# A change to a kernel

A Trainium2 kernel in raw Bass. Each change is traced through the code before it is run; then its result is given, and at the end why.

## The inputs

From the reference program:

~~~python
D_MODEL = 2048
BATCH = 1
SEQ = 256
DEPTH = 2
N_A_LAYERS = DEPTH // 2
N_B_LAYERS = DEPTH - N_A_LAYERS
Q_BLOCK = 128
ROPE_THETA = 10000.0
NORM_EPS = 1e-6
MLA_HEADS = 12
MLA_NOPE_DIM = 128
MLA_ROPE_DIM = 64
MLA_V_DIM = 128
Q_LORA_RANK = 512
KV_LORA_RANK = 512
DIFF_HEADS = 6
DIFF_HEAD_DIM = 128
DIFF_V_DIM = 2 * DIFF_HEAD_DIM
MEM_TOKENS = 256
MEM_HEADS = 4
MEM_HEAD_DIM = 128
D_FF = 5632
CONV_WIDTH = 3
A_IN_WIDTH = Q_LORA_RANK + KV_LORA_RANK + MLA_ROPE_DIM + MEM_HEADS * MEM_HEAD_DIM
B_IN_WIDTH = DIFF_HEADS * 2 * DIFF_HEAD_DIM + MEM_HEADS * MEM_HEAD_DIM
A_OUT_WIDTH = MLA_HEADS * MLA_V_DIM + MEM_HEADS * MEM_HEAD_DIM
B_OUT_WIDTH = DIFF_HEADS * DIFF_V_DIM + MEM_HEADS * MEM_HEAD_DIM
SHARED_KV_WIDTH = DIFF_HEADS * (2 * DIFF_HEAD_DIM + DIFF_V_DIM)
kernel_name = 'hybrid_mla_diffattn_yoco_convffn'
~~~

The reference program's inputs, by name, type and shape:

~~~text
x: float32 [1, 256, 2048]
mem: float32 [1, 256, 2048]
positions: int32 [1, 256]
a_attn_norm_pre: float32 [1, 2048]
a_w_in: float32 [1, 2048, 1600]
a_q_norm: float32 [1, 512]
a_w_uq: float32 [1, 512, 2304]
a_kv_norm: float32 [1, 512]
a_w_ukv: float32 [1, 512, 3072]
a_mem_norm: float32 [1, 2048]
a_w_mem_kv: float32 [1, 2048, 1024]
a_w_o: float32 [1, 2048, 2048]
a_attn_norm_post: float32 [1, 2048]
shared_kv_norm: float32 [2048]
shared_w_kv: float32 [2048, 3072]
b_attn_norm_pre: float32 [1, 2048]
b_w_in: float32 [1, 2048, 2048]
b_lambda_q1: float32 [1, 128]
b_lambda_k1: float32 [1, 128]
b_lambda_q2: float32 [1, 128]
b_lambda_k2: float32 [1, 128]
b_subln: float32 [1, 256]
b_mem_norm: float32 [1, 2048]
b_w_mem_kv: float32 [1, 2048, 1024]
b_w_o: float32 [1, 2048, 2048]
b_attn_norm_post: float32 [1, 2048]
ffn_norm_pre: float32 [2, 2048]
ffn_w_in: float32 [2, 2048, 11264]
ffn_conv_w: float32 [2, 3, 11264]
ffn_conv_b: float32 [2, 11264]
ffn_w_out: float32 [2, 5632, 2048]
ffn_norm_post: float32 [2, 2048]
~~~

## The kernel

This version passes the check below. Parts that the changes do not touch are left out, as marked.

~~~python
import math
from contextlib import ExitStack
import numpy as np
import concourse.bass as bass
from concourse import mybir
P = 128
F32 = mybir.dt.float32
F32R = mybir.dt.float32r
BF16 = mybir.dt.bfloat16
I32 = mybir.dt.int32
ALU = mybir.AluOpType
ACT = mybir.ActivationFunctionType
AX = mybir.AxisListType.X
S = 256
M = 256
TT = S // P
D = 2048
KC = D // P
AH, NOPE, RD = 12, 128, 64
# ... lines 20 to 27 left out
SCALE_A = float(NOPE + RD) ** -0.5
SCALE_B = float(HD) ** -0.5
NEG = -3.0e38
R = 4
# ... lines 32 to 59 left out
T_QPE, T_FFN0, T_KB, T_QB, T_FFN1 = 8, 11, 12, 13, 17
# ... lines 61 to 86 left out
PT_BANK_B, OUT_BANK_B = 4, 6
FREE_B = (5, 7)
def groups_before(phase, kind=None):
    return sum(n for k, n in GROUPS[:phase] if kind in (None, k))
def score_bank_a(t, j=0):
# ... lines 92 to 100 left out
def program(nc, x_in, mem_in, positions, inv_freq, w, vec, out):
    with ExitStack() as ctx:
        sem = lambda name: ctx.enter_context(nc.semaphore(name))
        base = 16512
        def at(name, shape, dt, offset):
            return nc.alloc_sbuf_tensor_at(name, shape, dt, offset=base + offset)
        KB = 1024
        X0, XT0, RING0, KVB0, H0, M0 = 0, 16 * KB, 48 * KB, 96 * KB, 104 * KB, 192 * KB
# ... lines 109 to 118 left out
        mT_hi = at("mT_hi", [P, KC, M], F32R, H0)
        mT_lo = at("mT_lo", [P, KC, M], F32R, H0 + 16 * KB)
        mem = at("mem", [P, 2, D], F32, H0 + 64 * KB)
        gain_rows = at("gain_rows", [P, P], F32, H0 + 80 * KB)
        conv_rows = at("conv_rows", [2 * FC, 2, 4, P], F32, H0 + 81 * KB)
        lam_rows = at("lam_rows", [P, 4, P], F32, H0 + 85 * KB)
        freq = at("freq", [P, 96], F32, H0 + 87 * KB)
# ... lines 126 to 128 left out
        latq_hi = at("latq_hi", [P, 4, S], F32R, H0)
        latq_lo = at("latq_lo", [P, 4, S], F32R, H0 + 4 * KB)
        latk_hi = at("latk_hi", [P, 4, S], F32R, H0 + 8 * KB)
        latk_lo = at("latk_lo", [P, 4, S], F32R, H0 + 12 * KB)
        lat = at("lat", [P, 2, TT, LORA], F32, H0 + 16 * KB)
        qnT = at("qnT", [P, AH, S], F32, H0 + 24 * KB)
        kT_a = at("kT_a", [P, AH, S], F32, H0 + 36 * KB)
        v_a = at("v_a", [P, TT, AH, P], F32, H0 + 48 * KB)
# ... lines 137 to 144 stand in the diff
        v_b = at("v_b", [P, TT, BH, VD], F32, H0 + 44 * KB)
        qT_b = at("qT_b", [P, 2 * BH, S], F32, H0 + 56 * KB)
        qmT_b = at("qmT_b", [P, MH, S], F32, H0 + 68 * KB)
        o_nat = at("o_nat", [P, BH, TT, VD], F32, H0 + 72 * KB)
        probs_d = at("probs_d", [P, 2, 2, 512], F32, XT0)
        pT_d = at("pT_d", [P, 2, 512], F32, XT0 + 8 * KB)
        unread_d = at("unread_d", [P, 4, VD], BF16, XT0 + 16 * KB)
        gain_ob = at("gain_ob", [P, D], F32, H0)
        probs = at("probs", [P, 2, 2, 512], F32, H0 + 12 * KB)
        pT = at("pT", [P, 2, 512], F32, H0 + 20 * KB)
        y_o = at("y_o", [P, TT, D], F32, H0 + 24 * KB)
        gain_o = at("gain_o", [P, D], F32, H0 + 80 * KB)
        hT_hi = at("hT_hi", [P, FC, S], F32R, H0)
        hT_lo = at("hT_lo", [P, FC, S], F32R, H0 + 44 * KB)
        u_gate = at("u_gate", [P, 4, S], F32, H0 + 84 * KB)
        u_value = at("u_value", [P, 4, S], F32, H0 + 40 * KB)
# ... lines 161 to 178 left out
        rstd = at("rstd", [P, TT], F32, m + 4544)
        rstd_mem = at("rstd_mem", [P, TT], F32, m + 4576)
        pos_i = at("pos_i", [P, TT], I32, m + 4544)
        pos_f = at("pos_f", [P, TT], F32, m + 4576)
        inv_sum = at("inv_sum", [P, BH, 4], F32, m + 4608)
# ... lines 184 to 189 stand in the diff
                a = a[:, :, 256:384] if rotary else a[:, :, 0:256]
                return a.rearrange("p c (h n) -> p c h n", h=2)
            a = a.rearrange("p c (h n) -> p c h n", h=2)
            return a[:, :, :, P:P + RD] if rotary else a[:, :, :, 0:P]
        def gain_row(s, c):
# ... lines 195 to 199 left out
        ps = ctx.enter_context(nc.psum_tensor("ps", [P, 8, 512], F32))
# ... lines 201 to 222 left out
        tr_ready = sem("tr_ready")
        tr_copied = sem("tr_copied")
# ... lines 225 to 229 left out
        std_ready = sem("std_ready")
        diag_ready = sem("diag_ready")
        x_piece = sem("x_piece")
        rstd_ready = sem("rstd_ready")
# ... lines 234 to 239 stand in the diff
        lam_exp = sem("lam_exp")
        s_ready = sem("s_ready")
        max_ready = sem("max_ready")
        e_ready = sem("e_ready")
# ... lines 244 to 258 left out
        ITEMS_A = []
        for m in range(MH):
            ITEMS_A += [("mem", m)] + [("mla", 3 * m + k) for k in range(3)]
        T0_B = len(ITEMS_A)
        def probs_b(t):
            return (probs_d if t < BH else probs)[:, t % 2]
        def pT_b(t):
            return (pT_d if t < BH else pT)[:, t % 2]
# ... lines 267 to 269 left out
        def _(sp):
            def load(s, src, per=0, i=None, width=1024):
                if s >= R:
                    sp.wait_ge(lo_ready, val(s - R + 1, per, i))
                dst = w_raw[:, s % R, 0:width]
                sp.dma_start(dst.rearrange("p (c n) -> p c n", c=src.shape[1]), src)\
                    .then_inc(w_landed[s % R], 16)
            def tile(s0, name, steps, n0, per=0, i=None, width=512, first=0):
                cols = slice(n0, n0 + width) if i is None else bass.ds(n0, width)
# ... lines 279 to 347 left out
        def _(pool):
# ... lines 349 to 361 left out
            pool.wait_ge(tr_copied, 4)
# ... lines 363 to 366 left out
            for k, (name, dst, step) in enumerate((("ffn_post0", gain_f, OUT0),
# ... lines 368 to 370 left out
                pool.dma_start(dst[:, :], vec[name].partition_broadcast(P)).then_inc(gain_landed, 16)
        @blk.tensor
        def _(pe):
# ... lines 374 to 377 left out
            def product(s0, steps, tile_no, xhi, xlo, parts, width=512, chunks=2, per=0, i=None,
# ... lines 379 to 386 left out
                for k, parts_now in turns:
# ... lines 388 to 395 left out
                    for c in range(chunks):
# ... lines 397 to 401 left out
                        for mode, bank, o0, on, tok, cols in parts_now:
                            dst = ps[:, bank if bank >= 4 else pair + bank, o0:o0 + on]
# ... lines 404 to 414 left out
                            for q, (st, mv) in enumerate(pairs):
                                mm = nc.tensor.matmul(dst, st, mv, start=first and q == 0,
                                                      stop=last and q == len(pairs) - 1,
                                                      skip_group_check=True)
# ... lines 419 to 477 left out
            done = {"C": 0, "N": 0}
            items_done = [0]
            def phase_free():
                if done["N"]:
                    pe.wait_ge(tr_lo, done["N"])
                if done["C"]:
                    pe.wait_ge(tr_copied, done["C"])
# ... lines 485 to 493 left out
            def latent_transpose(src, scaled_no):
                phase_free()
                pe.wait_ge(diag_ready, scaled_no)
                for g in range(2):
                    plain_transpose(src, g, range(TT)).then_inc(tr_ready, 1)
# ... lines 499 to 501 left out
            def token_row(diag_no):
                pe.wait_ge(diag_ready, diag_no)
                pe.wait_ge(consts_ready, 2)
                nc.tensor.matmul(ps[:, 4, 0:S], ones[:, :],
                                 diag[:, :, :].rearrange("p t n -> p (t n)"), start=True,
                                 stop=True, skip_group_check=True).then_inc(tr_ready, 1)
            def rope_transpose(bank, blocks, rope_no):
                pe.wait_ge(rope_ready, rope_no)
                for k, src in enumerate(blocks):
                    mm = nc.tensor.transpose(ps[:, bank, P * k:P * (k + 1)], src, ident[:, :])
                mm.then_inc(tr_ready, 1)
                done["C"] += 1
            rot = scratch[:, 0].rearrange("p a b -> p (a b)")
            def unrotated_transpose(bank, buffer, rows, raw_no):
                pe.wait_ge(raw_ready, raw_no)
                for t in range(TT):
                    mm = nc.tensor.transpose(ps[:, bank, P * t:P * t + rows],
                                             pe_raw[0:rows, buffer, P * t:P * (t + 1)],
                                             ident[0:rows, 0:rows])
                mm.then_inc(unrotated, 1)
            def attend_a():
                items, n = ITEMS_A, len(ITEMS_A)
                phase_free()
                def scores(t):
                    kind, h = items[t]
# ... lines 527 to 531 left out
                    b = score_bank_a(t)
                    for q in range(TT):
                        if kind == "mem":
                            mm = nc.tensor.matmul(ps[:, b, 256 * q:256 * q + M],
                                                  qmT_a[:, h, q * P:(q + 1) * P], kmT_a[:, h, :],
# ... lines 537 to 562 stand in the diff
                    else:
                        nc.tensor.matmul(dst[:, 0:S], v_a[:, 0, h, :], p[:, 0:S], start=True,
                                         stop=False, skip_group_check=True)
                        mm = nc.tensor.matmul(dst[:, P:S], v_a[:, 1, h, :], p[:, 2 * P:3 * P],
                                              start=False, stop=True, skip_group_check=True)
# ... lines 568 to 578 left out
            def causal(bank, q):
                return nc.tensor.matmul(ps[:, bank, P * 2 * q:P * 2 * q + P], ident_b[:, :],
                                        mask_b[:, :], start=False, stop=True,
                                        skip_group_check=True)
            def probs_transpose(kind, src, bank):
                if kind == "mem":
                    moves = [(256 * q + P * k, 256 * k + P * q) for q in range(2) for k in range(2)]
                else:
                    moves = [(0, 0), (P, P), (2 * P, 2 * P)]
                for a, b in moves:
                    mm = nc.tensor.transpose(ps[:, bank, b:b + P], src[:, a:a + P], ident[:, :])
                mm.then_inc(pT_ready, 1)
            def mem_output(dst, vm, h, p):
                for k in range(2):
                    mm = nc.tensor.matmul(dst[:, 0:S], vm[:, k, h, :], p[:, 256 * k:256 * k + S],
                                          start=k == 0, stop=k == 1)
                return mm
            def scores_b(t):
                if t in (1, 3, 4, 8, 9):
                    pe.wait_ge(e_ready, T0_B + (t - 1 if t >= 8 else t))
                if t in (0, 2):
                    pe.wait_ge(pair_act, BQ_T + 2 + t // 2)
                    pe.wait_ge(pair_dve, BQ_T + 2 + t // 2)
                    pe.wait_ge(tr_copied, c1 + 2 + t)
                if t == 4:
                    pe.wait_ge(tr_copied, c1 + 6)
# ... lines 605 to 608 left out
                if t < BH:
                    for j in range(2):
                        g, b = 2 * t + j, score_bank_b(t, j)
                        for q in range(TT):
                            nk = (q + 1) * P
                            nc.tensor.matmul(ps[:, b, P * q:P * q + nk],
                                             qT_b[:, g, q * P:(q + 1) * P], kT_b[:, g, 0:nk],
                                             start=q == 0, stop=False, skip_group_check=True)
                            mm = causal(b, q)
                else:
                    h, b = t - BH, score_bank_b(t, 0)
                    for q in range(TT):
                        mm = nc.tensor.matmul(ps[:, b, 256 * q:256 * q + M],
                                              qmT_b[:, h, q * P:(q + 1) * P], kmT_b[:, h, :],
                                              start=q == 0, stop=True, skip_group_check=True)
                mm.then_inc(s_ready, 1)
            def transposes_b(t):
                pe.wait_ge(p_ready, T0_B + t + 1)
                pe.wait_ge(pT_copied, T0_B + t)
                probs_transpose("diff" if t < BH else "mem", probs_b(t)[:, 0, :], PT_BANK_B)
            def outputs_b(t):
                pe.wait_ge(pT_copied, T0_B + t + 1)
                pe.wait_ge(o_lo, T0_B + t)
                p, dst = pT_b(t), ps[:, OUT_BANK_B, :]
                if t < BH:
                    nc.tensor.matmul(dst[:, 0:VD], p[:, 0:P], v_b[:, 0, t, :], start=True,
# ... lines 635 to 642 left out
            def sub_transpose(h, base_n):
# ... lines 644 to 651 left out
                mm.then_inc(tr_ready, 1)
            def keep_busy(n, bank=WARM_BANK, block=ident_b[:, :]):
                for _ in range(n):
                    nc.tensor.matmul(ps[:, bank, 0:P], block, block, start=True, stop=True,
                                     skip_group_check=True)
# ... lines 657 to 660 left out
            nc.tensor.transpose(ps[:, 3, 0:N_GAIN], gain_rows[0:N_GAIN, :],
                                ident[0:N_GAIN, 0:N_GAIN]).then_inc(tr_ready, 1)
            pe.wait_ge(consts_ready, 1)
            def mem_group(g):
# ... lines 665 to 667 left out
                plain_transpose(mem, g, range(TT)).then_inc(tr_ready, 1)
# ... lines 669 to 674 left out
            def conv_transposes(k):
                if k == DSTEPS // 2:
                    pe.wait_ge(conv_landed, 16)
                    pe.wait_ge(tr_lo, DSTEPS)
                    for layer in range(2):
# ... lines 680 to 683 left out
                        mm.then_inc(tr_ready, 1)
            def first_mem_tile():
                pair, begun = 2 * (MEMA_T % 2), set()
                def terms(k, c, x_part, w_part):
                    w = w_part[:, (MEMA + k) % R, 512 * c:512 * (c + 1)]
                    for mode, bank, o0, on, tok, cols in kv_parts():
                        a = x_part[:, 2 * k + c, tok]
                        st, mv = (a, cols(w)) if mode == "N" else (cols(w), a)
                        mm = nc.tensor.matmul(ps[:, pair + bank, o0:o0 + on], st, mv,
                                              start=bank not in begun, stop=False,
                                              skip_group_check=True)
                        begun.add(bank)
# ... lines 696 to 721 left out
            done["N"], done["C"] = DSTEPS, 4
# ... lines 723 to 727 left out
            def x_group(g):
                if g >= 4:
                    pe.wait_ge(tr_lo, base_n + g - 3)
                x_transpose(g, range(TT)).then_inc(tr_ready, 1)
# ... lines 732 to 735 left out
            kpe_parts = [("halves", 7, 0, 256, every, (lambda a: a[:, LORA:KVW + RD]))]
# ... lines 737 to 743 left out
            for j in range(6):
                product(UQ + j * LSTEPS, LSTEPS, UQ_T + j, latq_hi, latq_lo, uq_parts(), width=384,
                        after=lambda k: k == 0 and j > 0 and
                        unrotated_transpose(7, (j - 1) % 2, P, 1 + j))
                if j == 0:
                    phase_free()
# ... lines 750 to 761 stand in the diff
            def wide_product(s0, t0, steps, xhi, xlo, late=(), first_chunk=0):
                with pe.Fori(0, 2) as i:
                    for j in range(2):
                        product(s0 + j * steps, steps, t0 + j, xhi, xlo, n_parts(),
# ... lines 766 to 768 left out
            def ffn_in(s_in, t_in, pieces, diag_no):
# ... lines 770 to 776 left out
                for g in range(4):
                    if g % 2 == 0:
                        pe.wait_ge(x_piece, pieces + 3 + g // 2)
                    x_transpose(g, [1]).then_inc(tr_ready, 1)
# ... lines 781 to 783 left out
                done["C"] += 1
                tiles = lambda j, **kw: merged_product(s_in + j * DSTEPS, t_in + j, 4 * (j % 2), **kw)
                def between(k):
                    if k == 0:
                        pe.wait_ge(x_piece, pieces + len(FFN_PIECES))
                    if k < 4:
                        x_transpose(4 + k, range(TT)).then_inc(tr_ready, 1)
# ... lines 791 to 795 left out
                pe.wait_ge(tr_copied, done["C"])
# ... lines 797 to 807 left out
            def skv_transposes(k, part):
                if part == 1 and k == FSTEPS - 2:
                    phase_free()
                    pe.wait_ge(x_piece, PIECES_SKV + 1)
                    for g in range(4):
                        x_transpose(g, [0]).then_inc(tr_ready, 1)
# ... lines 814 to 819 left out
            def skv_first_tile():
                release(SKV_T)
                pair, started = 2 * (SKV_T % 2), set()
                def terms(k, t, x_part, w_part):
                    slot = (SKV + k) % R
                    for c in range(2):
                        mm = nc.tensor.matmul(ps[:, pair + t, :], x_part[:, 2 * k + c, tok_t[t]],
                                              w_part[:, slot, 512 * c:512 * (c + 1)],
                                              start=t not in started, stop=False,
                                              skip_group_check=True)
                        started.add(t)
                    return mm
                def x_group(g, tiles):
                    x_transpose(g, tiles).then_inc(tr_ready, 1)
# ... lines 834 to 874 left out
            for j in range(1, BH):
                skv_tile(j)
                if j >= 3:
                    pe.wait_ge(tr_copied, c0 + j - 2)
# ... lines 879 to 882 left out
            def rope_queries(rope_no):
                pe.wait_ge(tr_copied, c1 + 2 * (rope_no - 14))
# ... lines 885 to 889 left out
            pe.wait_ge(tr_copied, c0 + 4)
# ... lines 891 to 969 left out
        def _(act):
# ... lines 971 to 1012 left out
            def split_transposes(chunks, targets, following=None, start=3):
                for g in range(chunks // 2):
                    count["tr"] += 1
                    act.wait_ge(tr_ready, count["tr"])
# ... lines 1017 to 1024 left out
            def copy_transposed(dst, bank):
                count["tr"] += 1
                act.wait_ge(tr_ready, count["tr"])
                nc.scalar.activation(dst, ps[:, bank, 0:dst.free_size()], ACT.Copy)\
                    .then_inc(tr_copied, 1)
# ... lines 1030 to 1034 left out
            act.wait_ge(tr_copied, 1)
            def mem_hi(g):
                count["tr"] += 1
                act.wait_ge(tr_ready, count["tr"])
                nc.scalar.activation(mT_hi[:, 2 * g:2 * g + 2, :].rearrange("p c m -> p (c m)"),
                                     ps[:, 4 + g % 4, :], ACT.Copy).then_inc(tr_hi, 1)
# ... lines 1041 to 1053 left out
            copy_transposed(rstd_row[:, :], 4)
            def kv_epilogue(t, kT, heads, s_end):
                act.wait_ge(step_used, s_end)
                nc.scalar.activation(kT[:, heads, :].rearrange("p h s -> p (h s)"),
                                     ps[:, 2 * (t % 2), :], ACT.Copy).then_inc(pair_act, 1)
            def mem_v_epilogue(t, v, heads, s_end):
                act.wait_ge(step_used, s_end)
                for u in range(2):
                    a = nc.scalar.activation(v[:, u, heads, :].rearrange("p h n -> p (h n)"),
                                             ps[:, 2 * (t % 2) + 1, 256 * u:256 * (u + 1)], ACT.Copy,
# ... lines 1064 to 1067 left out
            mem_v_epilogue(MEMA_T, vm_a, slice(0, 2), MEMA + DSTEPS)
# ... lines 1069 to 1076 left out
            for layer in range(2):
                copy_transposed(conv[:, layer].rearrange("p j c -> p (j c)"), 5 + layer)
            splits_to(MEMB + AHEAD)
            mem_v_epilogue(MEMA_T + 1, vm_a, slice(2, 4), MEMB)
# ... lines 1081 to 1086 left out
            mem_v_epilogue(MEMB_T, vm_b, slice(0, 2), MEMB + DSTEPS)
            split_transposes(KC, [(GAIN_ROWS["a_pre"], xT_hi)], MEMB + DSTEPS + AHEAD, 0)
            splits_to(QLAT + AHEAD)
            mem_v_epilogue(MEMB_T + 1, vm_b, slice(2, 4), QLAT)
            act.wait_ge(rstd_ready, 1)
            def latent_epilogue(k, t, s_end):
                act.wait_ge(step_used, s_end)
                pr = 2 * (t % 2)
                nc.scalar.activation(lat[:, k, 0, :], ps[:, pr, :], ACT.Copy, scale=rstd[:, 0:1])\
# ... lines 1096 to 1100 left out
            def to_turn(dst, src):
                return nc.scalar.activation(dst, src, ACT.Copy).then_inc(raw_ready, 1)
            def raw_epilogue(t, width, s_end):
                act.wait_ge(step_used, s_end)
                pr = 2 * (t % 2)
                for u in range(TT):
                    a = nc.scalar.activation(rawv[:, u, 0:width], ps[:, pr + u, 0:width], ACT.Copy,
# ... lines 1108 to 1115 left out
            split_transposes(4, [(GAIN_ROWS["q_norm"], latq_hi)])
            splits_to(UQ + AHEAD)
            act.wait_ge(step_used, UQ)
            nc.scalar.activation(qmT_a[:, 0:2, :].rearrange("p h s -> p (h s)"),
                                 ps[:, 2 * (QMEM_T % 2), :], ACT.Copy).then_inc(pair_act, 1)
# ... lines 1121 to 1132 stand in the diff
                    act.wait_ge(unrotated, max(j, 1))
                to_turn(pe_raw[:, j % 2, :], ps[:, pr + 1, 0:S])
                nc.scalar.activation(qnT[:, 2 * j:2 * j + 2, :].rearrange("p h s -> p (h s)"),
                                     ps[:, pr, :], ACT.Copy).then_inc(pair_act, 1)
# ... lines 1137 to 1143 stand in the diff
            def exps(t, kind, bank, dst, scale):
                cuts = ((0, 256), (256, 512)) if kind == "mem" else ((0, P), (P, 3 * P))
                for j in range(2 if kind == "diff" else 1):
                    for q, (a, z) in enumerate(cuts):
                        sc = scale if kind != "mem" else rstd_mem[:, q:q + 1]
                        e = nc.scalar.activation(
                            dst[:, j, a:z], ps[:, bank(t, j), a:z], ACT.Exp, scale=sc,
                            bias=stat[:, t % 4, 2 * j + q:2 * j + q + 1],
                            accum_out=sums[:, t % 4, 2 * j + q:2 * j + q + 1])
                e.then_inc(e_ready, 1)
            def attend_a():
                def exps_a(t):
# ... lines 1156 to 1169 stand in the diff
                    act.wait_ge(o_ready, t + 1)
                    ch = h if kind == "mla" else 12 + h
                    nc.scalar.activation(xT_hi[:, ch, :], ps[:, 6 + t % 2, 0:S], ACT.Copy)\
                        .then_inc(o_hi, 1)
                n = len(ITEMS_A)
# ... lines 1175 to 1181 left out
            def exps_b(t):
# ... lines 1183 to 1185 left out
                exps(t, "diff" if t < BH else "mem", score_bank_b, probs_b(t), SCALE_B)
            def copy_pT_b(t):
# ... lines 1188 to 1191 left out
                nc.scalar.activation(pT_b(t)[:, 0:n], ps[:, PT_BANK_B, 0:n], ACT.Copy)\
                    .then_inc(pT_copied, 1)
            def output_b(t):
# ... lines 1195 to 1203 left out
                else:
                    nc.scalar.activation(xT_hi[:, MEM_CHUNK + t - BH, :], src[:, 0:S], ACT.Copy)\
                        .then_inc(o_hi, 1)
            def sub_hi(h):
                count["tr"] += 1
                act.wait_ge(tr_ready, count["tr"])
                for c in range(2):
                    g0 = GAIN_ROWS["subln"] + c
                    a = nc.scalar.activation(xT_hi[:, 2 * h + c, :],
                                             ps[:, FREE_B[h % 2], 256 * c:256 * c + S], ACT.Copy,
# ... lines 1214 to 1238 left out
            def square_x(t, half, pieces):
# ... lines 1240 to 1244 left out
            def hand_over_to_ffn(last_tile, s_in, gain, pieces):
# ... lines 1246 to 1250 left out
                for g in range(DSTEPS):
                    count["tr"] += 1
                    act.wait_ge(tr_ready, count["tr"])
# ... lines 1254 to 1265 left out
            def hand_over_to_skv(last_tile):
                def hi(g, t=None):
                    count["tr"] += 1
                    act.wait_ge(tr_ready, count["tr"])
# ... lines 1270 to 1291 left out
            def ffn_epilogues(layer, s_in, t_in, g_count):
                splits_to(s_in + CUT)
                def correction(i, j):
                    act.wait_ge(step_used, val(s_in + (j + 1) * DSTEPS, 2 * DSTEPS, i))
                    nc.scalar.activation((u_gate, u_value)[j][:, :, :],
                                         ps[:, 4 * j:4 * j + 4, S:2 * S], ACT.Copy).then_inc(pair_act, 1)
# ... lines 1298 to 1310 left out
                def hi_half(i):
                    act.wait_ge(h_ready, val(g_count + 1, 1, i))
                    nc.scalar.activation(hT_hi[:, bass.ds(i * 4, 4), :], scratch[:, 1],
                                         ACT.Copy).then_inc(h_hi, 1)
# ... lines 1315 to 1391 left out
            nc.scalar.activation(qmT_b[:, 0:2, :].rearrange("p h s -> p (h s)"),
                                 ps[:, 2 * ((BQ_T + 3) % 2), :], ACT.Copy).then_inc(pair_act, 1)
# ... lines 1394 to 1424 left out
        def _(dve):
# ... lines 1426 to 1533 left out
            def mem_lo(g):
# ... lines 1535 to 1537 left out
                nc.vector.tensor_tensor(mT_lo[:, ch, :].rearrange("p c m -> p (c m)"),
                                        ps[:, 4 + g % 4, :],
                                        mT_hi[:, ch, :].rearrange("p c m -> p (c m)").bitcast(F32),
                                        ALU.subtract).then_inc(tr_lo, 1)
# ... lines 1542 to 1563 left out
            dve.wait_ge(tr_copied, 1)
# ... lines 1565 to 1579 left out
            dve.wait_ge(tr_copied, 2)
            mem_k_epilogue(MEMA_T, kmT_a, slice(0, 2), MEMA + DSTEPS)
# ... lines 1582 to 1584 left out
            link(nc.vector.tensor_tensor(neglam[:, 0:1], neglam[:, 3:4], neglam[:, 2:3], ALU.subtract))
            link(nc.vector.tensor_scalar_add(neglam[:, 0:1], neglam[:, 0:1], -LAMBDA_INIT))
            mem_k_epilogue(MEMA_T + 1, kmT_a, slice(2, 4), MEMB)
# ... lines 1588 to 1598 left out
            mem_k_epilogue(MEMB_T, kmT_b, slice(0, 2), MEMB + DSTEPS)
            split_transposes(KC, [(GAIN_ROWS["a_pre"], xT_hi, xT_lo)], MEMB + DSTEPS + AHEAD, 0)
            splits_to(QLAT + AHEAD)
            mem_k_epilogue(MEMB_T + 1, kmT_b, slice(2, 4), QLAT)
            raw = scratch[:, 0].rearrange("p a b -> p (a b)")
            tmp = scratch[:, 1].rearrange("p a b -> p (a b)")
            def rotate(semaphore, value, row, width, c0, half, twice=False, src=None):
                dve.wait_ge(semaphore, value)
                v4 = lambda a: a[:, 0:TT * row].rearrange("p (t n) -> p t n", t=TT)[:, :, 0:width]\
                    .rearrange("p t (g d) -> p t g d", d=2 * half)
                xr, tr = v4(raw), v4(tmp)
                xs = xr if src is None else v4(src)
                g = width // (2 * half)
                wide = [P, TT, g, half]
                cos = cosine[:, :, c0:c0 + half].unsqueeze(2).to_broadcast(wide)
                sin = sine[:, :, c0:c0 + half].unsqueeze(2).to_broadcast(wide)
                a, b = (slice(0, half), slice(half, 2 * half))
                d = nc.vector.tensor_tensor(tr[:, :, :, a], xs[:, :, :, b], sin, ALU.mult)
                if not twice:
                    d.then_inc(pair_dve, 1)
                nc.vector.tensor_tensor(tr[:, :, :, b], xs[:, :, :, a], sin, ALU.mult)
                nc.vector.tensor_tensor(xr[:, :, :, a], xs[:, :, :, a], cos, ALU.mult)
                link(nc.vector.tensor_tensor(xr[:, :, :, b], xs[:, :, :, b], cos, ALU.mult))
                nc.vector.tensor_tensor(xr[:, :, :, a], xr[:, :, :, a], tr[:, :, :, a], ALU.subtract)
                d = nc.vector.tensor_tensor(xr[:, :, :, b], xr[:, :, :, b], tr[:, :, :, b], ALU.add)
                if twice:
                    link(d)
                    rows = raw[:, 0:TT * row].rearrange("p (t n) -> p t n", t=TT)
                    d = nc.vector.tensor_copy(rows[:, :, width:2 * width], rows[:, :, 0:width])
# ... lines 1628 to 1630 left out
                nc.vector.tensor_scalar(lat[:, k, 1, :], ps[:, 2 * (t % 2) + 1, :], rstd[:, 1:2], None,
                                        ALU.mult).then_inc(pair_dve, 1)
                scale_latent(k)
            splits_to(KVLAT + AHEAD)
            latent_epilogue(0, QLAT_T, KVLAT)
# ... lines 1636 to 1643 stand in the diff
                                            rstd[:, t:t + 1], None, ALU.mult)
            link(d)
            for t in range(TT):
                d = nc.vector.scalar_tensor_tensor(
                    out=raw[:, P * t:P * t + RD], in0=ps[:, 6, P * t + RD:P * (t + 1)],
                    scalar=rstd[:, t:t + 1], in1=raw[:, P * t:P * t + RD], op0=ALU.mult, op1=ALU.add)
            link(d)
            rotate(unrotated, 1, P, RD, 0, RD // 2, twice=True)
            splits_to(UQ + AHEAD)
            dve.wait_ge(step_used, UQ)
# ... lines 1654 to 1664 stand in the diff
                if kind == "mem":
                    n = 2
                    d = nc.vector.reduce_max(
                        m4[:, 0:2], ps[:, bank(t, 0), :].rearrange("p (q n) -> p q n", q=2), axis=AX)
                else:
                    n = 4 if kind == "diff" else 2
                    for j in range(n // 2):
                        for q, (a, z) in enumerate(((0, P), (P, 3 * P))):
                            d = nc.vector.reduce_max(m4[:, 2 * j + q:2 * j + q + 1],
                                                     ps[:, bank(t, j), a:z], axis=AX)
                link(d)
                if kind == "mem":
# ... lines 1677 to 1682 left out
            def normalise(t, kind, h, p):
                m4 = stat[:, t % 4, :]
                cuts = ((0, 256), (256, 512)) if kind == "mem" else ((0, P), (P, 3 * P))
                if kind == "diff":
                    link(nc.vector.reciprocal(inv_sum[:, h, :], m4[:, 4:8]))
                    link(nc.vector.scalar_tensor_tensor(
                        out=m4[:, 6:8], in0=inv_sum[:, h, 2:4], scalar=neglam[:, 0:1],
                        in1=m4[:, 4:6], op0=ALU.mult, op1=ALU.mult))
                    for q, (a, z) in enumerate(cuts):
                        d = nc.vector.scalar_tensor_tensor(
                            out=p[:, 0, a:z], in0=p[:, 1, a:z], scalar=m4[:, 6 + q:7 + q],
                            in1=p[:, 0, a:z], op0=ALU.mult, op1=ALU.add)
                else:
                    link(nc.vector.reciprocal(m4[:, 4:6], m4[:, 4:6]))
                    for q, (a, z) in enumerate(cuts):
                        d = nc.vector.tensor_scalar(p[:, 0, a:z], p[:, 0, a:z],
                                                    m4[:, 4 + q:5 + q], None, ALU.mult)
                d.then_inc(p_ready, 1)
            def attend_a():
                def output(t):
                    kind, h = ITEMS_A[t]
                    dve.wait_ge(o_hi, t + 1)
                    ch = h if kind == "mla" else 12 + h
                    nc.vector.tensor_tensor(xT_lo[:, ch, :], ps[:, 6 + t % 2, 0:S],
                                            xT_hi[:, ch, :].bitcast(F32), ALU.subtract)\
                        .then_inc(o_lo, 1)
                n = len(ITEMS_A)
                for t in range(n + 3):
                    if t < n:
                        dve.wait_ge(s_ready, t + 1)
                        maxima(t, ITEMS_A[t][0], score_bank_a, SCALE_A)
                    if 1 <= t <= n:
                        dve.wait_ge(e_ready, t)
                        normalise(t - 1, *ITEMS_A[t - 1], probs[:, (t - 1) % 2])
                    if t >= 3:
                        output(t - 3)
            def maxima_b(t):
                dve.wait_ge(s_ready, T0_B + t + 1)
                maxima(t, "diff" if t < BH else "mem", score_bank_b, SCALE_B)
            def normalise_b(t):
                dve.wait_ge(e_ready, T0_B + t + 1)
                normalise(t, "diff" if t < BH else "mem", t, probs_b(t))
            def output_b(t):
# ... lines 1726 to 1733 left out
                else:
                    ch = MEM_CHUNK + t - BH
                    nc.vector.tensor_tensor(xT_lo[:, ch, :], src[:, 0:S],
                                            xT_hi[:, ch, :].bitcast(F32), ALU.subtract)\
# ... lines 1738 to 1743 left out
            def sub_lo(h):
                count["N"] += 1
                dve.wait_ge(tr_hi, count["N"])
                for c in range(2):
                    g0 = GAIN_ROWS["subln"] + c
                    d = nc.vector.scalar_tensor_tensor(
                        out=xT_lo[:, 2 * h + c, :], in0=ps[:, FREE_B[h % 2], 256 * c:256 * c + S],
                        scalar=gcol[:, g0:g0 + 1], in1=xT_hi[:, 2 * h + c, :].bitcast(F32),
                        op0=ALU.mult, op1=ALU.subtract)
                d.then_inc(tr_lo, 1)
            attend_a()
            def wide_epilogue(s0, t0, steps, y, gain):
                count["gain"] += 1
                end = s0 + 4 * steps
                for j in range(3):
# ... lines 1759 to 1762 left out
                    pr, cols = 2 * ((t0 + j) % 2), slice(512 * j, 512 * (j + 1))
# ... lines 1764 to 1772 left out
                count["bank"] += 1
                dve.wait_ge(bank_squared, count["bank"])
# ... lines 1775 to 1777 left out
                def piece(t, a, z):
                    cols = slice(a, z)
# ... lines 1780 to 1794 left out
            def hand_over_to_ffn(stage, s_in, t_in, gain, no, copies):
# ... lines 1796 to 1827 left out
                dve.wait_ge(tr_copied, copies)
# ... lines 1829 to 1872 left out
            def ffn_epilogues(layer, s_in, t_in, g_count):
# ... lines 1874 to 1900 left out
                def lo_half(i):
                    dve.wait_ge(h_hi, val(g_count + 1, 1, i))
                    hs = bass.ds(i * 4, 4)
                    nc.vector.tensor_tensor(hT_lo[:, hs, :], scratch[:, 1], hT_hi[:, hs, :].bitcast(F32),
                                            ALU.subtract).then_inc(h_lo, 1)
# ... lines 1906 to 2018 left out
_GAINS = ["a_attn_norm_pre", "a_mem_norm", "b_mem_norm", "b_attn_norm_pre", "shared_kv_norm",
# ... lines 2020 to 2035 left out
def kernel(**inputs):
# ... lines 2037 to 2040 left out
    def give(name, v):
        arrays[f"in_{name}"] = np.ascontiguousarray(v)
        aps[name] = nc.dram_tensor(f"in_{name}", v.shape, mybir.dt.from_np(v.dtype),
                                   kind="ExternalInput").ap()
# ... lines 2045 to 2048 left out
    rows = [given[n].reshape(-1, P) for n in _GAINS]
# ... lines 2050 to 2062 left out
~~~

## The check

Each version is built for the chip and then run in the instruction-level simulator with its race detector on. The run must end, and the outputs must be finite and agree with the reference within bounds. A version can fail by a data race, a semaphore race, a deadlock, NaN or inf, wrong values, a read of memory that it has not written, or a refusal by the build. The simulator fills memory that was never written with NaN and refuses most reads of bytes that still belong to an earlier tile.

## Change 1, to the kernel above

~~~diff
--- before.py
+++ after.py
@@ -137,8 +137,11 @@
         qmT_a = at("qmT_a", [P, MH, S], F32, H0 + 60 * KB)
         kmT_a = at("kmT_a", [P, MH, M], F32, H0 + 64 * KB)
         vm_a = at("vm_a", [P, 2, MH, P], F32, H0 + 68 * KB)
-        qpT = at("qpT", [P, AH // 2, S], F32, H0 + 72 * KB)
-        kpT = at("kpT", [P, 2, S], F32, H0 + 78 * KB)
+        qp_low = at("qp_low", [P, AH // 2, S], F32R, H0 + 72 * KB)
+        qp_high = at("qp_high", [P, AH // 2, S], F32R, H0 + 16 * KB)
+        kp = at("kp", [P, 2, S], F32R, H0 + 78 * KB)
+        probs_a = at("probs_a", [P, 2, 2, 512], F32, H0)
+        pT_a = at("pT_a", [P, 2, 512], F32, H0 + 8 * KB)
         xbT_hi = at("xbT_hi", [P, KC, S], F32R, H0)
         xbT_lo = at("xbT_lo", [P, KC, S], F32R, H0 + 16 * KB)
         kT_b = at("kT_b", [P, 2 * BH, S], F32, H0 + 32 * KB)
@@ -184,6 +187,8 @@
         rstd_m = inv_sum[:, 0, 0:TT]
         ones = at("ones", [P, P], F32, m + 4704)
         assert m + 5216 + base <= 229344
+        def rotary_query(h):
+            return (qp_low if h < AH // 2 else qp_high)[:, h % (AH // 2), :]
         def uq_columns(buffer, s, rotary, sorted_):
             a = buffer[:, s % R, 0:768].rearrange("p (c n) -> p c n", c=2)
             if sorted_:
@@ -234,6 +239,7 @@
         raw_ready = sem("raw_ready")
         unrotated = sem("unrotated")
         rope_ready = sem("rope_ready")
+        rope_lo = sem("rope_lo")
         range_ready = sem("range_ready")
         trig_ready = sem("trig_ready")
         lam_prod = sem("lam_prod")
@@ -537,26 +543,33 @@
                                                   start=q == 0, stop=True, skip_group_check=True)
                             continue
                         nk = (q + 1) * P
-                        dst = ps[:, b, P * q:P * q + nk]
-                        nc.tensor.matmul(dst, qnT[:, h, q * P:(q + 1) * P], kT_a[:, h, 0:nk],
-                                         start=q == 0, stop=False, skip_group_check=True)
-                        nc.tensor.matmul(dst, qpT[:, h // 2, q * P:(q + 1) * P],
-                                         kpT[:, h % 2, 0:nk], start=False, stop=False,
+                        nc.tensor.matmul(ps[:, b, P * q:P * q + nk], qnT[:, h, q * P:(q + 1) * P],
+                                         kT_a[:, h, 0:nk], start=q == 0, stop=False,
                                          skip_group_check=True)
-                        mm = causal(b, q)
+                    if kind == "mla":
+                        pe.wait_ge(rope_lo, 1 + AH // 2)
+                        for q in range(TT):
+                            nk = (q + 1) * P
+                            for half in range(2):
+                                nc.tensor.matmul(ps[:, b, P * q:P * q + nk],
+                                                 rotary_query(h)[:, q * P:(q + 1) * P],
+                                                 kp[:, half, 0:nk], start=False, stop=False,
+                                                 skip_group_check=True)
+                        for q in range(TT):
+                            mm = causal(b, q)
                     mm.then_inc(s_ready, 1)
                 def transposes(t):
                     kind, h = items[t]
                     pe.wait_ge(p_ready, t + 1)
                     if t >= 2:
                         pe.wait_ge(pT_copied, t - 1)
-                    probs_transpose(kind, probs[:, t % 2, 0, :], 4 + t % 2)
+                    probs_transpose(kind, probs_a[:, t % 2, 0, :], 4 + t % 2)
                 def outputs(t):
                     kind, h = items[t]
                     pe.wait_ge(pT_copied, t + 1)
                     if t >= 2:
                         pe.wait_ge(o_lo, t - 1)
-                    p = pT[:, t % 2, :]
+                    p = pT_a[:, t % 2, :]
                     dst = ps[:, 6 + t % 2, :]
                     if kind == "mem":
                         mm = mem_output(dst, vm_a, h, p)
@@ -750,12 +763,14 @@
                 else:
                     if j >= 3:
                         pe.wait_ge(tr_copied, groups_before(T_QPE, "C") + j - 2)
+                        pe.wait_ge(rope_lo, 1 + j - 2)
                     rope_transpose(4 + (j - 1) % 2, qpe_blocks, 1 + j)
             for j in range(6):
                 product(UKV + j * LSTEPS, LSTEPS, UKV_T + j, latk_hi, latk_lo, kv_parts(),
                         after=lambda k: k == 0 and j == 0 and unrotated_transpose(7, 1, P, 7))
                 if j == 0:
                     pe.wait_ge(tr_copied, groups_before(T_QPE, "C") + 4)
+                    pe.wait_ge(rope_lo, 1 + 4)
                     rope_transpose(5, qpe_blocks, 7)
             pe.wait_ge(tr_lo, done["N"])
             attend_a()
@@ -1121,12 +1136,17 @@
             split_transposes(4, [(GAIN_ROWS["kv_norm"], latk_hi)])
             count["tr"] += 1
             act.wait_ge(tr_ready, count["tr"])
-            nc.scalar.activation(kpT[0:RD, 0, :], ps[0:RD, 6, 0:S], ACT.Copy)
-            nc.scalar.activation(kpT[RD:P, 1, :], ps[RD:P, 6, 0:S], ACT.Copy).then_inc(tr_copied, 1)
+            nc.scalar.activation(kp[:, 0, :], ps[:, 6, 0:S], ACT.Copy).then_inc(tr_copied, 1)
+            def rotary_hi(j, bank):
+                count["tr"] += 1
+                act.wait_ge(tr_ready, count["tr"])
+                for h, rows in ((2 * j, slice(0, RD)), (2 * j + 1, slice(RD, P))):
+                    a = nc.scalar.activation(rotary_query(h)[rows, :], ps[rows, bank, 0:S], ACT.Copy)
+                a.then_inc(tr_copied, 1)
             for j in range(6):
                 splits_to(UQ + (j + 1) * LSTEPS + AHEAD)
                 if j:
-                    copy_transposed(qpT[:, j - 1, :], 4 + (j - 1) % 2)
+                    rotary_hi(j - 1, 4 + (j - 1) % 2)
                 act.wait_ge(step_used, UQ + (j + 1) * LSTEPS)
                 pr = 2 * ((UQ_T + j) % 2)
                 if j != 1:
@@ -1137,7 +1157,7 @@
             for j in range(6):
                 splits_to(UKV + (j + 1) * LSTEPS + AHEAD)
                 if j == 0:
-                    copy_transposed(qpT[:, 5, :], 5)
+                    rotary_hi(5, 5)
                 if j == 5:
                     load_table(ACT.Exp)
                 kv_epilogue(UKV_T + j, kT_a, slice(2 * j, 2 * j + 2), UKV + (j + 1) * LSTEPS)
@@ -1156,14 +1176,14 @@
                     act.wait_ge(max_ready, t + 1)
                     if t >= 2:
                         act.wait_ge(pT_ready, t - 1)
-                    exps(t, ITEMS_A[t][0], score_bank_a, probs[:, t % 2], SCALE_A)
+                    exps(t, ITEMS_A[t][0], score_bank_a, probs_a[:, t % 2], SCALE_A)
                 def copy_pT(t):
                     kind, h = ITEMS_A[t]
                     act.wait_ge(pT_ready, t + 1)
                     if t >= 2:
                         act.wait_ge(o_ready, t - 1)
                     n = 512 if kind == "mem" else 3 * P
-                    nc.scalar.activation(pT[:, t % 2, 0:n], ps[:, 4 + t % 2, 0:n], ACT.Copy)\
+                    nc.scalar.activation(pT_a[:, t % 2, 0:n], ps[:, 4 + t % 2, 0:n], ACT.Copy)\
                         .then_inc(pT_copied, 1)
                 def output(t):
                     kind, h = ITEMS_A[t]
@@ -1636,8 +1656,6 @@
             splits_to(QMEM + AHEAD)
             latent_epilogue(1, KVLAT_T, QMEM)
             split_transposes(4, [(GAIN_ROWS["q_norm"], latq_hi, latq_lo)])
-            nc.vector.memset(kpT[RD:P, 0, :], 0.0)
-            nc.vector.memset(kpT[0:RD, 1, :], 0.0)
             dve.wait_ge(unrotated, 1)
             for t in range(TT):
                 d = nc.vector.tensor_scalar(raw[:, P * t:P * t + RD], ps[:, 6, P * t:P * t + RD],
@@ -1654,11 +1672,26 @@
             nc.vector.tensor_copy(qmT_a[:, 2:4, :].rearrange("p h s -> p (h s)"),
                                   ps[:, 2 * (QMEM_T % 2) + 1, :]).then_inc(pair_dve, 1)
             split_transposes(4, [(GAIN_ROWS["kv_norm"], latk_hi, latk_lo)])
+            rotary_no = groups_before(T_QPE, "C")
+            dve.wait_ge(tr_copied, rotary_no)
+            nc.vector.tensor_tensor(kp[:, 1, :], ps[:, 6, 0:S], kp[:, 0, :].bitcast(F32),
+                                    ALU.subtract).then_inc(rope_lo, 1)
+            def rotary_lo(j, bank):
+                dve.wait_ge(tr_copied, rotary_no + j + 1)
+                upper, lower = slice(0, RD), slice(RD, P)
+                for h, rows, other in ((2 * j, upper, lower), (2 * j + 1, lower, upper)):
+                    d = nc.vector.tensor_tensor(rotary_query(h)[other, :], ps[rows, bank, 0:S],
+                                                rotary_query(h)[rows, :].bitcast(F32), ALU.subtract)
+                d.then_inc(rope_lo, 1)
             for j in range(6):
                 splits_to(UQ + (j + 1) * LSTEPS + AHEAD)
+                if j:
+                    rotary_lo(j - 1, 4 + (j - 1) % 2)
                 rotate(unrotated, 2 + j, P, P, 0, RD // 2, src=ps[:, 7, 0:TT * P])
             for j in range(6):
                 splits_to(UKV + (j + 1) * LSTEPS + AHEAD)
+                if j == 0:
+                    rotary_lo(5, 5)
                 v_epilogue(UKV_T + j, v_a, slice(2 * j, 2 * j + 2), UKV + (j + 1) * LSTEPS)
             def maxima(t, kind, bank, scale):
                 m4 = stat[:, t % 4, :]
~~~

### Trace

1. The hunks, in order.
   - H1: `qpT` and `kpT` (F32) give way to F32R tensors `qp_low` (H0+72K), `qp_high` (H0+16K) and `kp` (H0+78K). It also adds `probs_a` (H0) and `pT_a` (H0+8K).
   - H2: helper `rotary_query(h)`.
   - H3: new semaphore `rope_lo`.
   - H4: PE `attend_a`. The rotary part becomes two F32R matmuls per q. Transposes and outputs read `probs_a` and `pT_a`.
   - H5: PE waits on `rope_lo` before reusing banks 4 and 5.
   - H6, H7: ACT writes `kp[:, 0]`, and `rotary_hi` writes the query high parts.
   - H8: ACT `exps_a` and `copy_pT` use `probs_a` and `pT_a`.
   - H9: the two DVE memsets of `kpT` go.
   - H10: DVE writes `kp[:, 1]`, and `rotary_lo` writes the low parts.

2. Layout, in KiB from H0.
   - `probs_a` is 2·2·512·4 B = 8, so 0–8, over `latq_hi` and `latq_lo`. `pT_a` is 8–12, over `latk_hi`.
   - `qp_high` is 6·256·4 B = 6, so 16–22, over `lat` (16–24).
   - `qp_low` is 72–78 and `kp` 78–80, the bytes of `qpT` and `kpT`.
   - The old `probs` is 12–20 and the old `pT` 20–24, so both share bytes with `qp_high`. Any remaining user of the old names in layer A matters.

3. Is `lat` dead before `qp_high` is written? Its last PE readers are the latent transposes. ACT passes the `tr_ready` waits for them inside `split_transposes(4, [(GAIN_ROWS["kv_norm"], latk_hi)])` before any `rotary_hi`. Heads 6 and up come only from j = 3. Are `latq_*` and `latk_hi` dead before `exps_a`? `exps_a` waits `max_ready`, which follows `s_ready` from PE scores issued after all UQ and UKV products. The Trainium skill's TensorE page says that matmuls complete in program order, so this closes.

4. Arithmetic of the rotary split. For even h, rows 0–63 hold q_hi and rows 64–127 hold q_lo; odd h is the mirror. `twice=True` duplicates the key rows, so `kp[:, 0]` is k_hi on both halves and `kp[:, 1]` is k_lo on both. The two matmuls sum to (q_hi+q_lo)(k_hi+k_lo). All 128 rows of `kp` and of each query are written, so removing the zero memsets leaves no unwritten row.

5. Operand legality. Both F32R matmul operands are written as F32R by ACT or DVE. In `rotary_lo`, in0 is PSUM and in1 is SBUF at the same start partition; only the output starts 64 partitions away. There is one PSUM input and one SBUF input, so the rule on two SBUF inputs in different quadrants does not apply. The output is in SBUF, so the PSUM write rules do not apply either.

6. PSUM accumulation. `start=q == 0` clears the bank's bits once. q=1 writes columns 128–383 onto clear bits and overwrites. The F32R matmuls and `causal` then add. Splitting the q loop keeps one clear per bank, so the sums are right.

7. Bank reuse and counts. With N = `groups_before(T_QPE, "C")`, the key copy brings `tr_copied` to N and DVE then makes `rope_lo` 1. Pair j−1 is copied at N+j and `rope_lo` becomes 1+j.
   - PE at j=3 reuses bank 4, last holding pair 0: it waits N+1 and `rope_lo` 2, matching.
   - At j=5 it waits N+3 and 4 for pair 2, matching.
   - Pair 5 reuses bank 5 after pair 3: N+4 and 5, matching.
   - Scores of the first mla item wait for 7 = key plus six pairs, matching.

8. Could the new DVE wait close a cycle? DVE at j=1 waits N+1. That needs ACT `rotary_hi(0)`, which needs the PE `rope_transpose` at j=1, which needs `rope_ready` 2 from DVE's `rotate` at j=0, already issued. DVE has also done `splits_to(UQ + 2*LSTEPS + AHEAD)`, enough for PE product 1. Later trips and the last (UKV j=0) repeat this. No cycle appears.

9. Who normalises `probs_a`? ACT writes `probs_a[:, t % 2]` and PE transposes `probs_a[:, t % 2, 0, :]`. Between them stands DVE's `attend_a`, printed outside every hunk: `normalise(t - 1, *ITEMS_A[t - 1], probs[:, (t - 1) % 2])`. That still names `probs`, at 12–20 KiB. Inside, `tensor_scalar(p[:, 0, a:z], ...)` multiplies the old region by 1/sum, and `p_ready` rises as though the work were done.

10. Consequence for item 0 (mem). ACT puts exponentials at 0–2 KiB. DVE scales 12–14 KiB, the dead `latk_lo`. PE then transposes raw exponentials, so its output is larger by each row's sum, up to 256. All 16 items are affected in the same way, with sums that differ by row and head; no later per-token normalisation can remove factors that differ between heads.

11. Second damage. For odd t the old buffer is 16–18 KiB, which is `qp_high` for heads 6 and 7. Items 1, 3 and 5 scale those queries before item 9 (head 6) scores. The bytes read are fully written by then and finite, and the factors are reciprocals of positive sums, so NaN and an unwritten read do not follow.

12. Is there a race on those bytes? `normalise(9)` on DVE comes after `maxima(10)`, which waits `s_ready` 11, so the scores of item 10 (head 7) have finished. `normalise(7)` against scores(9) rests on PE's wait for `p_ready` 8 in `transposes(7)`. The PE loop that would have to order it before scores(9) is left out; scores running two items ahead could leave that pair unordered.

13. Does the handover of `probs_a` itself stay ordered? ACT raises `e_ready`, DVE waits for it and then raises `p_ready`, and PE waits for that. Reuse waits `pT_ready` t−1. The chain is complete, and only the scaling is missing.

14. Weighing. The missed rename is certain on every schedule and gives finite, wrong attention outputs in layer A. The possible race of step 12 depends on an unprinted PE loop order and ranks second. The forecast is wrong values.

Verdict before the run: it gives wrong values (chance of passing: 2 in 100).

### Result

The version read memory that it had not written, or went out of bounds.

~~~text
RuntimeError: Attempt to read data for sbuf tensor probs_95 (id: 52) accessed memory that's potentially conflicting with
  - latk_lo_71 (line 106, 
~~~

## Trying a fix

Step 9 found this. `probs_95` is the old `probs` that DVE's `normalise` call still reads; for item 0 its 12–14 KiB lie over `latk_lo_71`. The cut message gives id 52 and line 106. That argument must name `probs_a`; no other printed layer A use remains.

~~~diff
--- before.py
+++ after.py
@@ -1747,5 +1747,5 @@
                     if 1 <= t <= n:
                         dve.wait_ge(e_ready, t)
-                        normalise(t - 1, *ITEMS_A[t - 1], probs[:, (t - 1) % 2])
+                        normalise(t - 1, *ITEMS_A[t - 1], probs_a[:, (t - 1) % 2])
                     if t >= 3:
                         output(t - 3)
~~~

DVE now scales the bytes that ACT filled before `e_ready` and that PE transposes after `p_ready`, so the refused read goes, and with it the stray scaling of `qp_high`. Layout and counts stay as they are. The remaining risk is a fault that the early stop hid: a left-out user of bytes 0–12 KiB, or a refusal of the half-written query tiles. The printed waits on `rope_lo` and `tr_copied` match, so a pass is likely. Chance of passing: 86 in 100.

The patched version passed the check.

The run confirms that `probs_a` in DVE's `normalise` call is enough for the check; the patched version was not run on a chip. The patch cures the fault: DVE now scales the exponentials that ACT wrote and PE transposes. It adds no wait and keeps all of the change. The printed code shows no other place to mend.

## Why change 1 failed

The rule is the check's own: the simulator "refuses most reads of bytes that still belong to an earlier tile". Before the change, `exps_a` wrote through `probs` first, so `normalise` read bytes that `probs` itself had written.

A chip has no such ownership check by anything printed. By the code, it would scale dead latents and part of `qp_high`, while PE transposed unnormalised exponentials: finite wrong output (not run).

The trace in hindsight. Step 9 found the missed name. The false step is 11: "NaN and an unwritten read do not follow", carried into step 14's "finite, wrong attention outputs". It assumed that bytes written under any name may be read under `probs`. Step 10 itself had "DVE scales 12–14 KiB, the dead `latk_lo`", and the check's text makes that first normalisation a refused read, which stops the run before any output is compared.

Step 11's span is also loose: every odd item is mla, whose cuts end at column 384, so 16–17.5 KiB would be scaled, all of head 6 and half of head 7. Step 12's possible second fault, the unordered scaling of `qp_high`, is absent from the patched version, since `normalise` no longer touches those bytes in layer A.

To carry over. When a change moves a buffer to a new name at a new offset, search every engine's code for the old name. An in-place operation left on it works on the wrong bytes. Where another tensor wrote them last, this simulator refuses the read before any value is compared.
